# Causal masking in the stick-breaking attention scores: additive mask matmul replaced by a start marker in the suffix-product scan

A Trainium2 kernel in Tile, reviewed for correctness before it was run.

## The reference

~~~python
import jax, jax.numpy as jnp
from jax import lax
import numpy as np
D_MODEL = 1024
BATCH = 1
SEQ = 1024
DEPTH = 1
N_META = 16
BLOCK = 128
MIX_WIDTH = D_MODEL
HG_HEADS = 4
HG_DK = 128
HG_DV = (MIX_WIDTH // 2) // HG_HEADS
SB_HEADS = 8
SB_DH = (MIX_WIDTH // 2) // SB_HEADS
HG_KEY = HG_HEADS * HG_DK
HG_VAL = HG_HEADS * HG_DV
SB_W = SB_HEADS * SB_DH
IN_COLS = 2 * HG_KEY + 2 * HG_VAL + 3 * SB_W
D_FF = ((8 * D_MODEL // 3 + 127) // 128) * 128
RMS_EPS = 1e-6
kernel_name = "hymba_hgrn2_stickbreaking_macaron"
def rms_norm(x, gain):
    xf = x.astype(jnp.float32)
    y = xf * lax.rsqrt(jnp.mean(xf * xf, axis=-1, keepdims=True) + RMS_EPS)
    return (y * gain.astype(jnp.float32)).astype(x.dtype)
def swiglu(h, w_in, w_out):
    gu = h @ w_in
    g, u = jnp.split(gu, 2, axis=-1)
    return (jax.nn.silu(g) * u) @ w_out
def split_heads(t, n_heads):
    b, l, w = t.shape
    return t.reshape(b, l, n_heads, w // n_heads).transpose(0, 2, 1, 3)
def hgrn2(q_raw, f_raw, i_raw, g_raw, lb, out_gain, valid):
    b, L, _ = q_raw.shape
    n_chunks = L // BLOCK
    lbf = lb.astype(jnp.float32)
    z = f_raw.astype(jnp.float32)
    f = lbf + (1.0 - lbf) * jax.nn.sigmoid(z)
    vmask = valid[None, :, None]
    logf = jnp.where(vmask, jnp.log(f), 0.0)
    k = jnp.where(vmask, (1.0 - lbf) * jax.nn.sigmoid(-z), 0.0)
    q = jax.nn.silu(q_raw.astype(jnp.float32))
    v = i_raw.astype(jnp.float32)
    def to_chunks(t, n_heads):
        t = split_heads(t, n_heads)
        t = t.reshape(b, n_heads, n_chunks, BLOCK, t.shape[-1])
        return jnp.moveaxis(t, 2, 0)
    qc, kc, vc, lfc = (to_chunks(q, HG_HEADS), to_chunks(k, HG_HEADS),
                       to_chunks(v, HG_HEADS), to_chunks(logf, HG_HEADS))
    causal = jnp.tril(jnp.ones((BLOCK, BLOCK), dtype=bool))[:, :, None]
    def step(S, inp):
        qk, kk, vk, lf = inp
        bcum = jnp.cumsum(lf, axis=-2)
        o_inter = jnp.einsum('bhtd,bhdv->bhtv', qk * jnp.exp(bcum), S)
        diff = bcum[:, :, :, None, :] - bcum[:, :, None, :, :]
        decay = jnp.exp(jnp.where(causal, diff, -jnp.inf))
        attn = jnp.einsum('bhtd,bhsd,bhtsd->bhts', qk, kk, decay)
        o_intra = jnp.einsum('bhts,bhsv->bhtv', attn, vk)
        b_last = bcum[:, :, -1:, :]
        S_new = (jnp.exp(b_last[:, :, 0, :])[..., None] * S
                 + jnp.einsum('bhsd,bhsv->bhdv', kk * jnp.exp(b_last - bcum), vk))
        return S_new, o_inter + o_intra
    S0 = jnp.zeros((b, HG_HEADS, HG_DK, HG_DV), jnp.float32)
    _, ys = lax.scan(step, S0, (qc, kc, vc, lfc))
    o = jnp.moveaxis(ys, 0, 2).reshape(b, HG_HEADS, L, HG_DV).transpose(0, 2, 1, 3)
    o = rms_norm(o, out_gain.reshape(HG_HEADS, HG_DV)).reshape(b, L, HG_VAL)
    return o * jax.nn.silu(g_raw.astype(jnp.float32))
def stick_breaking(q_raw, k_raw, v_raw, q_gain, k_gain, valid):
    b, L, _ = q_raw.shape
    n_blocks = L // BLOCK
    q = rms_norm(split_heads(q_raw.astype(jnp.float32), SB_HEADS), q_gain)
    k = rms_norm(split_heads(k_raw.astype(jnp.float32), SB_HEADS), k_gain)
    v = split_heads(v_raw.astype(jnp.float32), SB_HEADS)
    scale = 1.0 / np.sqrt(SB_DH).astype(np.float32)
    kpos = jnp.arange(L, dtype=jnp.int32)
    qb = jnp.moveaxis(q.reshape(b, SB_HEADS, n_blocks, BLOCK, SB_DH), 2, 0)
    starts = jnp.arange(n_blocks, dtype=jnp.int32) * BLOCK
    def block(args):
        qblk, start = args
        qpos = start + jnp.arange(BLOCK, dtype=jnp.int32)
        z = jnp.einsum('bhqd,bhkd->bhqk', qblk, k) * scale
        allowed = (kpos[None, :] < qpos[:, None]) & valid[None, :]
        log_beta = jnp.where(allowed, jax.nn.log_sigmoid(z), -jnp.inf)
        log_keep = jnp.where(allowed, jax.nn.log_sigmoid(-z), 0.0)
        suffix = lax.cumsum(log_keep, axis=3, reverse=True) - log_keep
        w = jnp.exp(log_beta + suffix)
        return jnp.einsum('bhqk,bhkd->bhqd', w, v)
    out = lax.map(block, (qb, starts))
    out = jnp.moveaxis(out, 0, 2).reshape(b, SB_HEADS, L, SB_DH)
    return out.transpose(0, 2, 1, 3).reshape(b, L, SB_W)
def setup_inputs(seed: int = 0) -> dict:
    key = jax.random.key(seed)
    ks = jax.random.split(key, 16)
    f32 = jnp.float32
    nrm = lambda k, shape, s: jax.random.normal(k, shape, f32) * s
    gain = lambda k, shape: 1.0 + 0.02 * jax.random.normal(k, shape, f32)
    return {
        "x": jax.random.normal(ks[0], (BATCH, SEQ, D_MODEL), f32),
        "meta_tokens": nrm(ks[1], (N_META, D_MODEL), 1.0),
        "ffn1_norm": gain(ks[2], (DEPTH, D_MODEL)),
        "ffn1_w_in": nrm(ks[3], (DEPTH, D_MODEL, 2 * D_FF), D_MODEL ** -0.5),
        "ffn1_w_out": nrm(ks[4], (DEPTH, D_FF, D_MODEL), D_FF ** -0.5),
        "mix_norm": gain(ks[5], (DEPTH, D_MODEL)),
        "w_in": nrm(ks[6], (DEPTH, D_MODEL, IN_COLS), D_MODEL ** -0.5),
        "hgrn_lb_logits": nrm(ks[7], (DEPTH + 1, HG_KEY), 0.5),
        "hgrn_out_norm": gain(ks[8], (DEPTH, HG_VAL)),
        "sb_q_norm": gain(ks[9], (DEPTH, SB_DH)),
        "sb_k_norm": gain(ks[10], (DEPTH, SB_DH)),
        "w_out": nrm(ks[11], (DEPTH, MIX_WIDTH, D_MODEL), MIX_WIDTH ** -0.5),
        "ffn2_norm": gain(ks[12], (DEPTH, D_MODEL)),
        "ffn2_w_in": nrm(ks[13], (DEPTH, D_MODEL, 2 * D_FF), D_MODEL ** -0.5),
        "ffn2_w_out": nrm(ks[14], (DEPTH, D_FF, D_MODEL), D_FF ** -0.5),
    }
def reference(x, meta_tokens, ffn1_norm, ffn1_w_in, ffn1_w_out, mix_norm, w_in,
              hgrn_lb_logits, hgrn_out_norm, sb_q_norm, sb_k_norm, w_out,
              ffn2_norm, ffn2_w_in, ffn2_w_out):
    b = x.shape[0]
    pad = (-N_META) % BLOCK
    meta = jnp.broadcast_to(meta_tokens.astype(x.dtype)[None], (b, N_META, D_MODEL))
    h = jnp.concatenate([jnp.zeros((b, pad, D_MODEL), x.dtype), meta, x], axis=1)
    Lp = h.shape[1]
    valid = jnp.arange(Lp, dtype=jnp.int32) >= pad
    lb_all = jnp.cumsum(jax.nn.softmax(hgrn_lb_logits.astype(jnp.float32), axis=0), axis=0)
    for l in range(DEPTH):
        h = h + 0.5 * swiglu(rms_norm(h, ffn1_norm[l]), ffn1_w_in[l], ffn1_w_out[l])
        u = rms_norm(h, mix_norm[l]) @ w_in[l]
        hq, hf, hi, hg, sq, sk, sv = jnp.split(
            u, np.cumsum([HG_KEY, HG_KEY, HG_VAL, HG_VAL, SB_W, SB_W])[:6].tolist(), axis=-1)
        o_hg = hgrn2(hq, hf, hi, hg, lb_all[l], hgrn_out_norm[l], valid)
        o_sb = stick_breaking(sq, sk, sv, sb_q_norm[l], sb_k_norm[l], valid)
        o = jnp.concatenate([o_hg, o_sb], axis=-1).astype(h.dtype)
        h = h + o @ w_out[l]
        h = h + 0.5 * swiglu(rms_norm(h, ffn2_norm[l]), ffn2_w_in[l], ffn2_w_out[l])
    return h[:, pad + N_META:, :]
_drawn_inputs = setup_inputs
def setup_inputs(seed=0):
    import zlib
    import numpy as np
    out = dict(_drawn_inputs(seed))
    spreads = {}
    factors = {'meta_tokens': 3.144,
     'ffn1_norm': 5.987,
     'mix_norm': 3.866,
     'hgrn_lb_logits': 2.742,
     'hgrn_out_norm': 24.694,
     'sb_q_norm': 31.146,
     'sb_k_norm': 29.159,
     'ffn2_norm': 21.654}
    for name, (base, spread) in spreads.items():
        noise = np.random.default_rng([zlib.crc32(name.encode()), seed]).standard_normal(out[name].shape)
        drawn = base * np.exp(spread * noise) if base else spread * noise
        out[name] = __import__('jax').numpy.asarray(drawn.astype(out[name].dtype))
    for name, factor in factors.items():
        out[name] = (out[name] * factor).astype(out[name].dtype)
    return out
~~~

## The kernel before

This version passed the check below.

Parts that the change does not touch are left out, as marked.

~~~python
from contextlib import ExitStack
from itertools import chain, islice
import numpy as np
import concourse.bacc as _bacc
import concourse.bass as bass
import concourse.tile as tile
from concourse import mybir
from concourse.bass_utils import run_bass_kernel_spmd
F32 = mybir.dt.float32
F32R = mybir.dt.float32r
BF16 = mybir.dt.bfloat16
U8 = mybir.dt.uint8
AF = mybir.ActivationFunctionType
ALU = mybir.AluOpType
PSUM = bass.MemoryType.PSUM
DRAM = bass.MemoryType.DRAM
P = 128
D = 1024
KT = D // P
SEQ = 1024
META = 16
T = META + SEQ
D_FF = 2816
EPS = 1e-6
HALVES = [(META, 512), (META + 512, 512)]
CHUNKS = [(META + 512, 512), (0, 264), (264, 264)]
PIECES = [(0, 264), (264, 264), (528, 256), (784, 256)]
LEVELS = [1, 2, 4, 8, 16, 32, 64]
NEG = -1e30
# ... lines 30 to 38 left out
class Block:
# ... lines 40 to 42 left out
    def pool(self, name, bufs=1, space=None, ctx=None, side=None):
# ... lines 44 to 48 left out
        return (ctx or self.ctx).enter_context(
            self.tc.tile_pool(name=name, bufs=bufs, **kw)
        )
    def column(self, src, n, name):
        t = self.const.tile([P, n], F32, name=name)
        self.loads.append((t, src.rearrange("(k p) -> p k", p=P)))
        return t
    def setup(self):
# ... lines 57 to 59 left out
        c.tile([P, 240], F32, name="base")
        self.pool("edge", side="right").tile([P, 504], F32, name="edge")
        self.dram = self.pool("scratch", space=DRAM)
        self.ident = c.tile([P, P], F32, name="ident")
        nc.vector.memset(self.ident, 1.0)
        nc.gpsimd.affine_select(
            out=self.ident, in_=self.ident, pattern=[[-1, P]],
            compare_op=ALU.is_equal, fill=0.0, base=0, channel_multiplier=1,
        )
        self.ones_d = c.tile([P, P], F32, name="ones_d")
        nc.vector.memset(self.ones_d, 1.0 / D)
        self.eps = c.tile([P, 1], F32, name="eps")
        nc.vector.memset(self.eps, EPS)
        nc.scalar.activation(c.tile([P, 1], F32, name="root"), self.eps, AF.Sqrt)
# ... lines 74 to 79 left out
        self.qg, self.kg, self.qg8 = (c.tile([P, 1], F32, name=x) for x in ("qg", "kg", "qg8"))
# ... lines 81 to 84 left out
        self.mx, self.lb, self.lbc = (c.tile([P, 4], F32, name=x) for x in ("mx", "lb", "lbc"))
        self.ident_b, self.neg_b = (c.tile([P, P], BF16, name=x) for x in ("ident_b", "neg_b"))
        self.masks = c.tile([P, len(LEVELS), P], U8, name="masks")
        self.ss = c.tile([P, 9, 2], F32, name="ss_x")
        self.ng1 = c.tile([P, KT], F32, name="ng1")
# ... lines 90 to 100 left out
    def masks_blank(self, sd):
        nc = self.nc
        nc.vector.memset(sd, 1.0)
        nc.vector.tensor_copy(self.ident_b, self.ident)
        nc.vector.memset(self.neg_b, 0.0)
    def masks_cut(self, sd):
        nc = self.nc
        nc.gpsimd.affine_select(
            out=self.neg_b, in_=self.neg_b, pattern=[[-1, P]],
            compare_op=ALU.is_gt, fill=NEG, base=0, channel_multiplier=1,
        )
        for i, n in enumerate(LEVELS):
            nb = P // (2 * n)
            for h in range(2):
                v = sd[:, i, :].rearrange("s (b h r) -> s b h r", h=2, r=n)[:, :, h, :]
                at = n * (1 - h)
                nc.gpsimd.affine_select(
                    out=v, in_=v, pattern=[[-2 * n, nb], [0, n]],
                    compare_op=ALU.is_ge, fill=0.0, base=-at, channel_multiplier=1,
                )
                nc.gpsimd.affine_select(
                    out=v, in_=v, pattern=[[2 * n, nb], [0, n]],
                    compare_op=ALU.is_gt, fill=0.0, base=at + n, channel_multiplier=-1,
                )
    def weights(self, name, raw, split, ctx, on_vector=False):
        self.wp = self.pool(name, ctx=ctx)
        self.raw_bufs, self.w_bufs, self.split_on_vector = raw, split, on_vector
        self.w_tags = "wh", "wl"
    def split_ahead(self, pool, groups):
        nc = self.nc
        def load(views):
            raws = []
            for v in views:
                t = self.early_raw.tile([P, 512], F32, tag="raw", name="early", bufs=4)
# ... lines 135 to 137 left out
        def blocks():
            ahead = []
            for i, (views, makes) in enumerate(groups):
                if not ahead:
                    ahead.append(load(views))
                    yield None
# ... lines 144 to 152 left out
        for block in blocks():
# ... lines 154 to 156 left out
            if made:
                dst, src = made
                both = pool.tile([P, 2, 512], F32R, tag="both", name="both", bufs=3)
# ... lines 160 to 166 left out
    def quad_group(self, pool, w_in, col, dst):
# ... lines 168 to 173 left out
        def kept(name, op, x, y):
            t = s[name] = pool.tile([P, 512], F32, tag="sum", name="sum", bufs=2)
# ... lines 176 to 187 left out
    def split_w(self, view, parts=None):
        nc = self.nc
        n = int(np.prod(view.shape[1:]))
        if parts is not None:
            got = []
            for i, tag in enumerate(self.w_tags):
                t = self.wp.tile([P, n], F32R, tag=tag, name="w" + "hl"[i], bufs=self.w_bufs)
# ... lines 195 to 197 left out
        raw = self.wp.tile([P, n], F32, tag="raw", name="raw", bufs=self.raw_bufs)
        to = raw.rearrange("p (k f) -> p k f", k=view.shape[1]) if len(view.shape) == 3 else raw
        self.last_load = nc.sync.dma_start(to, view)
        hi = self.wp.tile([P, n], F32R, tag="wh", name="wh", bufs=self.w_bufs)
# ... lines 202 to 205 left out
        lo = self.wp.tile([P, n], F32R, tag="wl", name="wl", bufs=self.w_bufs)
        nc.vector.tensor_sub(lo, raw, hi.bitcast(F32))
        return hi, lo
    def col_tile(self, w, col):
        return self.split_w(
            w[:, col : col + P].rearrange("(k p) f -> p k f", p=P), self.parted.get(col)
        )
    def product(self, ps, w, xh, xl, c0, n, ks=None):
        nc = self.nc
        wh, wl = w
        nk = xh.shape[1]
        for k in ks or range(nk):
            s = slice(k * P, (k + 1) * P)
            xs = xh[:, k, c0 : c0 + n]
            nc.tensor.matmul(ps, wh[:, s], xs, start=k == 0, stop=False)
            nc.tensor.matmul(ps, wl[:, s], xs, start=False, stop=False)
            nc.tensor.matmul(
                ps, wh[:, s], xl[:, k, c0 : c0 + n], start=False, stop=k == nk - 1
            )
    def inv_rms_rows(self, acc, n, pool, pps, tag="nps"):
        nc = self.nc
        nr = -(-n // P)
        ps = pps.tile([P, nr], F32, tag=tag, name="nps")
# ... lines 229 to 234 left out
        r = pool.tile([P, nr], F32, tag="inv_rms", name="inv_rms", bufs=2)
# ... lines 236 to 242 left out
    def spread_rows(self, r, n, pool, pps, tag="nps"):
        nc = self.nc
        ps = pps.tile([P, n], F32, tag=tag, name="spread")
        for i in range(-(-n // P)):
            m = min(P, n - i * P)
            d = pool.tile([P, P], F32, tag="diag", name="diag", bufs=4)
            nc.vector.tensor_scalar(
                d[:m, :m], self.ident[:m, :m], r[:m, i : i + 1], float(D), ALU.mult, ALU.mult
            )
            nc.tensor.matmul(
# ... lines 253 to 255 left out
    def square(self, acc, hT, k, c0, n, pool, eng=None):
# ... lines 257 to 260 left out
        sq = pool.tile([P, n], F32, tag="nsq", name="nsq", bufs=4)
        nc.scalar.activation(sq, hT[:, k, c0 : c0 + n], AF.Square)
        (eng or nc.vector).tensor_add(acc, acc, sq)
    def normed(self, hT, gain, k, c, n, r):
        t = hT[:, k, c : c + n]
        self.nc.vector.scalar_tensor_tensor(t, t, gain[:, k : k + 1], r, ALU.mult, ALU.mult)
        return t
    def halve(self, pair, src, j):
# ... lines 269 to 279 left out
    def blocks_b(self, hT, gain, cs, n, r, ops, pool):
# ... lines 281 to 284 left out
        for j in range(4):
# ... lines 286 to 288 left out
            t2.append(pool.tile([P, n], F32, tag="nsq", name="t2", bufs=4))
# ... lines 290 to 304 left out
    def fast_in(self, ops, n, w_in, actD, openers, ev0, open_ev, feed=None, meta=None, spare=None,
# ... lines 306 to 310 left out
        def operand(src):
            hi = wp.tile([P, 4, P], F32R, tag="wh", name="wh", bufs=3)
            nc.scalar.copy(hi, src)
            lo = wp.tile([P, 4, P], F32R, tag="wl", name="wl", bufs=3)
# ... lines 315 to 317 left out
        def block(i, h, col):
            t = wp.tile([P, 4, P], F32, tag="raw", name="raw", bufs=self.in_bufs)
# ... lines 320 to 326 left out
        def made(x, op, y, turns):
            if turns == 2:
                t = self.early_raw.tile([P, 4, P], F32, tag="raw", name="s", bufs=4)
            else:
                t = wp.tile([P, 4, P], F32, tag="s", name="s", bufs=3)
# ... lines 332 to 334 left out
        def parted(src):
# ... lines 336 to 338 left out
            for i, tag in enumerate(tags):
                t = wp.tile([P, 4, P], F32R, tag=tag, name="w" + "hl"[i],
# ... lines 341 to 395 left out
        def quad(col, take, opened=None, turns=0, keep=None):
            w = weights(col, opened, turns)
            ps, ready = {}, []
            def go(bank, op, start):
                if start:
                    ps[bank] = pin.tile([P, n], F32, tag="q" + bank, name="q" + bank, bufs=2)
# ... lines 402 to 407 left out
            def first():
                p = go("a", "B11", True)
                p1 = keep if keep is not None else ev0.tile(
# ... lines 411 to 414 left out
            def kept(name, x, y):
                if feed and opened == "second":
                    t = wp.tile([P, n], F32, tag="s", name=name, bufs=3)
                else:
                    t = ev["p"].tile([P, n], F32, tag=name, name=name, bufs=1 if feed else 2)
# ... lines 420 to 452 left out
        def pair(f, opened=None):
            sg = {}
            kept = spare(f // 2) if opened and spare else (None, None, None)
            def tile_of(i, j):
                pool = ev0 if (i, j) == (0, 0) else ev["p"]
                sg[i, j] = kept[2] if (i, j) == (0, 0) and kept[2] is not None else pool.tile(
# ... lines 459 to 469 left out
            def up(i, j, ps, plus):
# ... lines 471 to 473 left out
                else:
                    u = ev["p"].tile([P, n], F32, tag="u", name="u", bufs=2)
# ... lines 476 to 484 left out
            def combined():
# ... lines 486 to 488 left out
                def made(x, y):
                    t = ev["p"].tile([P, n], F32, tag="t", name="t", bufs=self.t_bufs)
# ... lines 491 to 539 left out
    def fast_out(self, hT, cs, n, w_out, actD, ready, between=lambda a, q: None,
# ... lines 541 to 544 left out
        sk = op.tile([P, nq, 512], F32, name="sk")
        ak = op.tile([P, nq, 512], F32, name="ak")
# ... lines 547 to 549 left out
        def fresh():
            return ring.tile([P, 512], F32, tag="raw", name="raw", bufs=self.ring_bufs)
# ... lines 552 to 555 left out
        def right(key, n):
            t = ring.tile([P, n], F32, tag="act", name="act", bufs=self.act_bufs)
# ... lines 558 to 622 left out
        for bank, a, b, start, (i, j) in steps:
            if start:
                banks[bank] = [
                    pout.tile([P, n], F32, tag=f"{bank}{m}", name="o") for m in range(4)
# ... lines 627 to 682 left out
    def turned(self, rows, ks, banks):
        nc = self.nc
        ps = {k: self.pin.tile([P, 512], F32, tag="q" + x, name="xps", bufs=2)
# ... lines 686 to 692 left out
    def open_tokens(self, ops, opened, prepare, rows_at, ev, operands):
# ... lines 694 to 697 left out
        junk = [rp.tile([P, D], (BF16, U8)[i], name=f"junk{i}") for i in range(2)]
        order = [q for i in range(0, len(opened), 2) for _ in range(2) for q in opened[i : i + 2]]
        def rows_in(r0):
            got = []
            for i in range(4):
                row = rp.tile([P, D], F32, tag="row", name="row", bufs=8)
# ... lines 704 to 707 left out
        def apart(name, pool):
            return [pool.tile([P, 512], F32, name=f"{name}{j}") for j in range(4)]
# ... lines 710 to 712 left out
        b22 = [ev.tile([P, 512], F32, tag=x, name="b22", bufs=1 + (x == "t"))
               for x in ("t", "t", "sg01", "sg10")]
        sd = self.pool("sd", ctx=pools["masks"]).tile([P, len(LEVELS), P], F32, name="sd")
        kept = {}
        def spare(*ks):
            for k in ks:
                nc.scalar.mul((b11 + b21)[k], kept[k], g[k])
        def first(*ks):
            for k in ks:
                hi, lo = (t[:, k % 4, :] for t in ops[("B11", "B21")[k // 4]])
# ... lines 723 to 737 left out
        meta = rp.tile([META, D], F32, name="meta")
# ... lines 739 to 766 left out
        def turn_meta():
            ps = self.pin.tile([P, KT, META], F32, tag="qd", name="mps", bufs=2)
# ... lines 769 to 836 left out
    def meta_in(self, marks):
# ... lines 838 to 842 left out
        def finish():
            f, t = waiting.pop()
            ps = self.pin.tile([P, 4, 32], F32, tag="qd", name="mf", bufs=2)
# ... lines 846 to 853 left out
        def begin(col, blocks):
# ... lines 855 to 859 left out
            ps = self.pin.tile([P, P], F32, tag="qd", name="mq", bufs=2)
# ... lines 861 to 872 left out
            t = self.metas.tile([P, 2, P], F32, tag="mt", name="mt", bufs=2)[:, 0]
# ... lines 874 to 878 left out
    def turn_x(self, pool, xD):
        nc = self.nc
        places = [(r0, q) for r0 in [0, *range(META, T, P)] for q in range(2)]
        def load(i):
            r0, q = places[i]
            row = pool.tile([P, 512], F32, tag="xrow", name="xrow", bufs=1)
# ... lines 885 to 892 left out
        for i, (r0, q) in enumerate(places):
            t = pool.tile([P, 512], F32, tag="xt", name="xts", bufs=1)
            if r0 == 0:
                ps = self.pin.tile([P, 4, META], F32, tag="qd", name="xt", bufs=2)
# ... lines 897 to 916 left out
    def turn_back(self, pool, src, dst):
        nc, tc = self.nc, self.tc
        places = [(m, half) for half in range(2) for m in range(KT)]
        def load(i):
            m, half = places[i]
            t = pool.tile([P, 512], F32, tag="hcol", name="hcol", bufs=2)
# ... lines 923 to 936 left out
        for i, place in enumerate(places):
            t = pool.tile([P, 512], F32, tag="hrow", name="hrow", bufs=2)
# ... lines 939 to 944 left out
    def proj_bank(self, n):
        self.proj_tags.reverse()
        return self.pproj.tile([P, n], F32, tag=self.proj_tags[0], name="proj", bufs=1)
# ... lines 948 to 968 left out
    def hgrn_fill(self, xh, xl, pool, dst):
# ... lines 970 to 972 left out
        def staged(n):
            return pool.tile([P, 512], F32, tag="st", name="st", bufs=4)[:, :n]
# ... lines 975 to 1023 left out
    def level_bank(self, shape, name):
        self.level_banks = self.level_banks[::-1]
        tag = self.level_banks[0]
        return (self.pz if tag == "z" else self.po).tile(shape, F32, tag=tag, name=name)
    def hgrn_attend(self, h, pool, src, oH):
        nc = self.nc
        def tile_of(name, n):
            return pool.tile([P, n], F32, tag=name, name=name, bufs=3)
        QA, KB, F, vT = (tile_of(x, n) for x, n in (("QA", SEQ), ("KB", SEQ), ("F", SEQ), ("vT", T)))
        KM, FM, TM = (tile_of(x, META) for x in ("KM", "FM", "TM"))
# ... lines 1034 to 1042 left out
        vm, kms = (
            pool.tile([META, P], F32, tag=x, name=x, bufs=3) for x in ("vm", "kms")
# ... lines 1045 to 1086 left out
        def level(i, n):
# ... lines 1088 to 1094 left out
            kp = pool.tile([P, 4 * P], F32, tag="KP", name="KP", bufs=2)
# ... lines 1096 to 1127 left out
        km = self.ptr.tile([P, P], F32, tag="tr", name="km")
# ... lines 1129 to 1131 left out
        for q in range(2):
            ps = self.ptr.tile([P, 4, P], F32, tag="tr", name="knp")
# ... lines 1134 to 1141 left out
        S = F.rearrange("p (c d) -> p c d", d=P)
        ps = self.ptr.tile([P, P], F32, tag="tr", name="s0")
        nc.tensor.matmul(ps, kms, vm, start=True, stop=True)
        nc.vector.tensor_copy(S[:, 0, :], ps)
        for q in range(2):
            ps = self.ptr.tile([P, 4, P], F32, tag="tr", name="up")
# ... lines 1148 to 1180 left out
        for half, on in enumerate(outs):
            ps = self.ptr.tile([P, 4, P], F32, tag="tr", name="onp")
# ... lines 1183 to 1195 left out
    def sb_project(self, p, xh, xl, pool, mix, dst):
        nc = self.nc
        vT = pool.tile([P, T], F32, tag="vTs", name="vTs", bufs=2)
        kT = pool.tile([P, T + META], F32, tag="kT", name="kT", bufs=2)
        nc.gpsimd.memset(kT[:, T:], 1.0)
        qT = pool.tile([P, SEQ], F32, tag="qT", name="qT", bufs=2)
# ... lines 1202 to 1229 left out
    def put_split(self, dst, k, s, t, pool, gain=None):
# ... lines 1231 to 1234 left out
        hi = pool.tile([P, n], F32R, tag="ohi", name="ohi", bufs=bufs)
        lo = pool.tile([P, n], F32R, tag="olo", name="olo", bufs=bufs)
        if gain is None:
            nc.scalar.copy(hi, t)
            nc.gpsimd.tensor_sub(lo, t, hi.bitcast(F32))
        else:
            nc.scalar.mul(hi, t, gain[:, 0:1])
            nc.vector.scalar_tensor_tensor(
                lo, t, gain[:, 0:1], hi.bitcast(F32), ALU.mult, ALU.subtract
            )
        eng.dma_start(dst[k, :, 0, s], hi.bitcast(F32))
        eng.dma_start(dst[k, :, 1, s], lo.bitcast(F32))
    def sb_v(self, p, vT, mix, vD):
        nc = self.nc
        yield 0, 6000
        for c0, nb, m in ((META, 16, 32), (META + 512, 16, 32), (0, 1, META)):
            y = mix.tile([P, nb, 32], F32, tag="vt", name="vt", bufs=2)
# ... lines 1252 to 1255 left out
            t = mix.tile([P, nb, 2, 32], F32R, tag="vhl", name="vhl", bufs=2)
# ... lines 1257 to 1269 left out
    def sb_qk(self, p, qT, kT, pool, mix, dst):
        nc = self.nc
        ss, other = (
            pool.tile([P, 65], F32, tag=x, name=x, bufs=2) for x in ("sbs", "sbo")
        )
        nat = pool.tile([P, 65, 32], F32, tag="nat", name="nat", bufs=2)
        rows = [(qT, 0, 0, 16), (qT, 512, 16, 16), (kT, 0, 32, 16), (kT, 512, 48, 17)]
        for src, c0, b0, nb in rows:
            y = nat[:, b0 : b0 + nb]
            nc.vector.transpose(y.rearrange("p b d -> p (b d)"), src[:, c0 : c0 + 32 * nb])
            sq = pool.tile([P, 17, 32], F32, tag="sq4", name="sq4", bufs=2)[:, :nb]
# ... lines 1281 to 1290 left out
        for _, _, b0, nb in rows:
            y = nat[:, b0 : b0 + nb]
            nc.gpsimd.tensor_mul(
                y, y, ss[:, b0 : b0 + nb].unsqueeze(2).broadcast_to([P, nb, 32])
            )
        yield 0, 6000
# ... lines 1297 to 1304 left out
    def flip(self, src, spans):
        ps = self.ptr.tile([P, len(spans), P], F32, tag="tr", name="flip")
        for j, (s0, m) in enumerate(spans):
            self.nc.tensor.transpose(ps[:m, j, :], src[:, s0 : s0 + m], self.ident)
        return ps
    def sb_jobs(self, keys, fetch, pool):
# ... lines 1311 to 1315 left out
        def load(p, hh):
            rows = slice(64 * hh, 64 * hh + 64)
            qs = fetch.tile([P, SEQ], F32R, tag="qs", name="qs", bufs=2)
            ks = [fetch.tile([P, T], F32R, tag=f"ks{i}", name="ks", bufs=2) for i in range(2)]
            for i in range(2):
                part = slice(64 * i, 64 * i + 64)
                nc.sync.dma_start(qs.bitcast(F32)[part], qD[p, rows, i])
                for j in range(2):
                    nc.sync.dma_start(ks[j].bitcast(F32)[part], kD[p, rows, j])
            return qs, ks
        def load_v(p, hh):
            v = fetch.tile([P, 9, P], F32R, tag="v", name="v", bufs=2)
# ... lines 1328 to 1334 left out
        def job(p, hh, qs, ks, v, b0):
            sigs, acc, wm, wu = [], [], [], []
            score, turn, value = [], [], []
            for bi in range(2):
                score += self.sb_scores(pool, qs, ks, b0 + bi, sigs)
            def unit(u, bi):
                if bi == 0 or b0 == 4 * u - 1:
                    wu.append([
                        pool.tile([P, 4, 256], F32R, tag=f"wu{i}", name="wu", bufs=3)
# ... lines 1344 to 1348 left out
            def meta():
                wm.extend(kept["wm"][0])
                kept["wm"].reverse()
                ps = self.ptr.tile([META, 2, P], F32, tag="tr", name="flip")
                for bi in range(2):
                    nc.tensor.transpose(ps[:, bi, :], sigs[bi][:, :META], self.ident)
                self.sb_parts([t[:META] for t in wm], ps)
            for bi in range(2):
# ... lines 1357 to 1360 left out
            def values(j):
                if j == 0:
                    acc.append(self.po.tile([P, 256], F32, tag="o", name="oacc"))
# ... lines 1364 to 1367 left out
                else:
                    c = slice(128, 256) if j == b0 + 1 else slice(0, 256)
                    w = [t[:, j % 4, c] for t in wu[j // 4]]
                    vj = v[:, 1 + j]
                end = j == b0 + 2
                nc.tensor.matmul(o[:, c], vj, w[0], start=j == 0, stop=False,
                                 skip_group_check=True)
                nc.tensor.matmul(o[:64, c], vj[:, :64], w[1], start=False, stop=end,
                                 skip_group_check=True)
                if end:
                    self.sb_out(p, hh, b0, o, kept, pool, oD)
            for j in range(b0 + 3):
                value.append((240, lambda j=j: values(j)))
            return score, turn, value
        kept["wm"] = [[fetch.tile([P, 2, P], F32R, name=f"wm{j}{i}") for i in range(2)]
# ... lines 1383 to 1395 left out
        for i, (p, hh) in enumerate(heads):
            qs, ks = ahead
            if i:
                v = load_v(p, hh)
            for b0 in (0, 6, 2, 4):
                if b0 == 2 and i + 1 < len(heads):
                    ahead = load(*heads[i + 1])
                yield job(p, hh, qs, ks, v, b0)
    def sb_out(self, p, hh, b0, o, kept, pool, oD):
        nc = self.nc
        if hh == 0 and b0 == 0:
            kept["o"] = pool.tile([P, SEQ], F32, tag="ot", name="ot")
        s = slice(b0 * P, b0 * P + 256)
        t = pool.tile([P, 256], F32, tag="olow", name="olow", bufs=2)
# ... lines 1410 to 1417 left out
    def sb_scores(self, pool, qs, ks, b, sigs):
# ... lines 1419 to 1425 left out
        def piece(s0, n):
            last = s0 + n == nk
            if last:
                keep = pool.tile([P, nk + 1], F32, tag="keep", name="keep", bufs=3)
                sig = pool.tile([P, nk], F32, tag="sig", name="sig", bufs=6)
                nc.gpsimd.memset(keep[:, nk : nk + 1], 1.0)
                kept.append(keep)
                sigs.append(sig)
            keep, sig = kept[0], sigs[-1]
            z = self.pz.tile([P, n], F32, tag="z", name="z")
            nc.tensor.matmul(z, q, ks[0][:, s0 : s0 + n], start=True, stop=False)
            nc.tensor.matmul(z, q, ks[1][:, s0 : s0 + n], start=False, stop=not last)
            if last:
                nc.tensor.matmul(
                    z[:, n - P :], self.ident_b, self.neg_b, start=False, stop=True
                )
            nc.scalar.activation(keep[:, s0 : s0 + n], z, AF.Sigmoid, scale=-1.0)
            nc.scalar.activation(sig[:, s0 : s0 + n], z, AF.Sigmoid)
            first, end = max(s0, 1), nk + 1 if last else s0 + n
            kv = keep[:, first:end][:, ::-1]
            nc.vector.tensor_tensor_scan(
                out=kv, data0=kv, data1=self.idle.broadcast_to([P, end - first]),
                initial=1.0 if last else keep[:, end : end + 1],
                op0=ALU.mult, op1=ALU.bypass,
            )
            if s0 == 0:
                nc.gpsimd.tensor_mul(sig, sig, keep[:, 1 : nk + 1])
        return [
            (n * 0.84, lambda s0=s0, n=n: piece(s0, n))
            for s0 in reversed(range(0, nk, size)) for n in [min(size, nk - s0)]
        ]
    def rows_tile(self, k0, m):
# ... lines 1458 to 1461 left out
    def mix_out(self, k0, plan, o, ws, hD, hT, pool):
        nc = self.nc
        def part(m, half, k, kept):
            c0, n = HALVES[half]
            if k == 0:
                kept["w"] = ws.pop(m) if m in ws else self.rows_tile(k0, m)
                if not k0:
                    ws[m] = kept["w"]
                kept["ps"] = self.pproj.tile([P, n], F32, tag="proj", name="wo")
            ps = kept["ps"]
            self.product(ps, kept["w"], *o[half], 0, n, [k])
            if k == 3:
                h = hT[:, m, c0 - META : c0 - META + n]
                if k0:
                    nc.scalar.copy(h, ps)
                    nc.gpsimd.dma_start(h, hD[m, :, c0 : c0 + n], accum_op=ALU.add)
                else:
                    nc.vector.tensor_add(h, ps, h)
                    nc.gpsimd.dma_start(self.h2D[m, :, 512 * half : 512 * half + 512], h)
        for m, half in plan:
            kept = {}
            for k in range(4):
                yield 650, lambda a=(m, half, k, kept): part(*a)
    def braid(self, jobs, fill, share, turn, value):
        waiting = []
        owed = 0.0
        at = 0
        while True:
            job = next(jobs, None)
            for lag, steps in zip((0.0, turn, value), job or ()):
                total, done = sum(t for t, _ in steps), 0.0
                for t, f in steps:
                    waiting.append((at + lag + (done + t / 2) / total, t, f))
                    done += t
            if not waiting:
                break
            now = [x for x in waiting if x[0] < at + 1]
# ... lines 1499 to 1501 left out
            while owed > 0:
                step = next(fill, None)
                if step is None:
                    break
# ... lines 1506 to 1510 left out
            at += 1
    def weave(self, fill, streams=(), total=0.0, work=0.0, brief=False, steady=False):
        clock = spent = done = 0.0
        live = [[(9000 + 5000 * i) * brief, s, i] for i, s in enumerate(streams)]
# ... lines 1515 to 1517 left out
        while live or filling:
            if work:
                live.sort(key=lambda e: (max(e[0] - clock, 0.0), e[2]))
            else:
                live.sort(key=lambda e: e[0])
            if join is not None and any(e is join for e in ended):
                join = None
            ready = bool(live) and live[0][0] <= clock
            even = not work or spent * work <= (done + 6000) * total
            behind = steady and spent * work <= done * total
            if filling and join is None and (behind or not ready and (even or not live)):
                step = next(fill, None)
                if step is None:
                    if brief:
                        return
                    filling = False
                elif isinstance(step, tuple):
                    if step[0] == "start":
                        live.append([clock, step[1], 0])
                    elif not any(e is step[1] for e in ended):
                        join = step[1]
                else:
# ... lines 1540 to 1542 left out
            entry = live[0]
            clock = max(clock, entry[0])
            step = next(entry[1], None)
            if step is None:
# ... lines 1547 to 1552 left out
    def run(self):
        nc, tc, a = self.nc, self.tc, self.a
        self.setup()
        hD = self.dram.tile([KT, P, T], F32, name="hD")
        qD = self.dram.tile([4, P, 2, SEQ], F32, name="qD")
        kD = self.dram.tile([4, P, 2, T], F32, name="kD")
        vD = self.dram.tile([4, 2, 32, 36, P], F32, name="vD")
        oD = self.dram.tile([4, P, 2, SEQ], F32, name="oD")
        hgD = {x: self.dram.tile([4, P, T if x in "vfk" else SEQ], F32, name=f"hg_{x}")
               for x in "vfkqg"}
        self.parted, self.parted2 = {}, {}
        xD = self.dram.tile([KT, P, T], F32, name="xD")
# ... lines 1565 to 1568 left out
        act1D = {
            (q, x): self.dram.tile([P, n], F32, name=f"act1{q}{x}")
            for q in pairs for x in names
        }
        with ExitStack() as c0:
            with ExitStack() as c1:
                cm = ExitStack()
                self.metas = self.pool("metas", ctx=cm, side="right")
                self.xm = self.metas.tile([P, KT, 32], F32, name="xm")
                self.actm = self.metas.tile([P, D_FF // P, 32], F32, name="actm")
                self.sgm = self.metas.tile([P, 2, META], F32, name="sgm")
                self.metas.tile([P, 32], F32, name="even")
                nc.gpsimd.memset(self.xm, 0.0)
                nc.gpsimd.memset(self.actm, 0.0)
                with tc.manual_schedule(engines={nc.tensor.engine}), ExitStack() as c2:
                    ev0 = self.pool("ev10", ctx=c2)
# ... lines 1585 to 1592 left out
                    def operands(pool, names):
                        for x in names:
                            ops[x] = [pool.tile([P, 4, n], F32R, name=f"{x}{i}") for i in range(2)]
# ... lines 1596 to 1599 left out
                    def ahead_of_time(pool):
# ... lines 1601 to 1603 left out
                        for col in [2560, 3072, 2048]:
                            t = self.parted[col] = self.dram.tile([P, 2, D], F32, name=f"win{col}")
# ... lines 1606 to 1611 left out
                        for k0 in (4, 0):
                            for m in range(KT):
                                t = self.dram.tile([P, 2, 512], F32, name=f"wout{k0}{m}")
# ... lines 1615 to 1620 left out
                        for i in range(2):
                            for col in (2 * i * P, D_FF + 2 * i * P):
                                dst = [self.dram.tile([P, 2, 512], F32, name=f"w2in{col}{x}")
# ... lines 1624 to 1630 left out
                    def spare(q):
                        if q == 0:
                            return None, None, None
                        t = self.ahead.tile([P, 2, n], F32R, tag="both", name="both", bufs=3)
                        t = t.bitcast(F32)
                        sg = None
                        if q > 1:
                            sg = self.ahead.tile([P, n], F32, tag="sum", name="sum", bufs=2)
# ... lines 1639 to 1648 left out
                    def taken(at, step=True):
                        marks[at.ins.engine] = at.ins
                        if not step:
                            return
                        seen.append(at)
# ... lines 1654 to 1681 left out
                with tc.manual_schedule(engines={nc.tensor.engine}), ExitStack() as c2:
# ... lines 1683 to 1685 left out
                    self.parts = {
                        x: parts.tile([P, 8, 512], F32R, name=x) for x in ("w", "t")
# ... lines 1688 to 1694 left out
                    hT = ph.tile([P, KT, T], F32, name="hT")
# ... lines 1696 to 1698 left out
                    def norm_steps(t0, banks, engines, wait, turn):
                        acc = pn.tile([P, n], F32, tag="nacc", name="nacc", bufs=2)
# ... lines 1701 to 1710 left out
                        rs = pn.tile([P, n], F32, tag="spread", name="rs", bufs=1)
                        nc.scalar.copy(rs, ps)
                        yield
                        for k in range(KT):
                            t = pn.tile([P, n], F32, tag="nt", name="nt", bufs=2)
# ... lines 1716 to 1738 left out
                    def meta(step, q, blocks):
                        banks_at = {"A12": {0: "x3"}, "S3": {0: "y2", 1: "y3"}, "A22": {}}
                        if step not in banks_at:
                            return
                        held.extend((i, j, q, t) for (i, j), t in blocks.items())
# ... lines 1744 to 1747 left out
                        for i, j, at, t in sorted(held, key=lambda x: x[0]):
                            new = at == 0 and i in banks_at[step]
                            if new:
                                banks[i] = self.pout.tile(
# ... lines 1752 to 1757 left out
                        if q == last_q and step in ("A12", "S3"):
                            t = pn.tile([P, P], F32, tag="m0", name="m0", bufs=2)
# ... lines 1760 to 1764 left out
                        if step == "A22" and q == 5:
                            meta_add(0, self.pout.tile([P, 4, 32], F32, tag="y2", name="m"))
                    def meta_add(i, ps):
                        nc.tensor.transpose(
                            ps.rearrange("p m t -> p (m t)"), sums[i], self.ident
                        )
                        h = hT[:, 4 * i : 4 * i + 4, :META]
                        nc.vector.scalar_tensor_tensor(
                            h, ps[:, :, :META], 0.5, h, ALU.mult, ALU.add
                        )
                    def meta_norm(bank):
                        h = hT[:, :, :META]
                        sq = pn.tile([P, KT, META], F32, tag="m0", name="msq", bufs=2)
                        nc.scalar.activation(sq, h, AF.Square)
                        s = pn.tile([P, META], F32, name="ms")
# ... lines 1780 to 1787 left out
                        t = pn.tile([P, KT, META], F32, tag="m0", name="mn", bufs=2)
                        nc.vector.tensor_mul(
                            t, h, s.unsqueeze(1).broadcast_to([P, KT, META])
                        )
                        nc.vector.tensor_mul(
                            t, t, self.gm.unsqueeze(2).broadcast_to([P, KT, META])
                        )
                        xh, xl = hat
# ... lines 1796 to 1800 left out
                    def ready(step):
                        if step == "S3":
                            op_ctx.close()
                            px = self.pool("xhat1", ctx=c1)
                            hat.extend(
                                px.tile([P, KT, T], F32R, name=x) for x in ("xh", "xl")
# ... lines 1807 to 1842 left out
                    sums[1] = pn.tile([P, P], F32, tag="m0", name="m0", bufs=2)
                    nc.scalar.copy(sums[1], banks[1])
                    pout_ctx.close()
                    self.pproj = self.pool("pproj", 1, PSUM, c1)
                    self.proj_tags = ["proj0", "proj1"]
                    self.pn = self.pool("pn", 1, PSUM, c2)
# ... lines 1849 to 1851 left out
                    def early_bank(name, ci, tag):
                        m = CHUNKS[ci][1]
                        ps = self.early[name][ci] = (
                            pe.tile([P, m], F32, tag=tag, name="proj") if tag
# ... lines 1856 to 1858 left out
                    def project_early(ci, *plan):
                        t0, m = CHUNKS[ci]
                        banks = [early_bank(name, ci, tag) for name, _, tag in plan]
                        for k in range(KT):
                            for ps, (_, w, _) in zip(banks, plan):
                                self.product(ps, w, xh, xl, t0, m, [k])
                            if k == 3:
                                yield
                    last = norms[2]
                    for _ in range(4):
                        next(last)
                    wk, wv, wq = early_w
                    self.early_w = wq
                    key = project_early(0, ("k", wk, None))
                    next(key)
                    meta_add(1, pe.tile([P, 4, 32], F32, tag="e3", name="m"))
                    normed = meta_norm(lambda: pe.tile([P, META], F32, tag="e4", name="m"))
# ... lines 1876 to 1878 left out
                    next(value)
                    next(last)
                    drain(value)
                    drain(normed)
                    next(last)
                    query = project_early(0, ("q", wq, "e0"))
                    drain(query)
                    drain(last)
                    drain(project_early(1, ("k", wk, "e1"), ("v", wv, "e2")))
                    drain(project_early(2, ("k", wk, "e3"), ("v", wv, "e4")))
# ... lines 1889 to 1913 left out
                with tc.manual_schedule(engines={nc.tensor.engine}):
# ... lines 1915 to 1921 left out
                    with ExitStack() as c2:
# ... lines 1923 to 1925 left out
                        self.idle = self.pproj.tile([P, 1], F32, tag=tag, name="idle", bufs=1)
                        nc.vector.memset(self.idle, 0.0)
# ... lines 1928 to 1933 left out
                    self.wide = hg.tile([P, 5, 512], U8, name="wide")
# ... lines 1935 to 1952 left out
            self.h2D = self.dram.tile([KT, P, SEQ], F32, name="h2D")
            h2R = self.dram.tile([SEQ, D], F32, name="h2R")
            ph = self.pool("h2")
            hT = ph.tile([P, KT, SEQ], F32, tag="h2", name="hT2", bufs=1)
            (cA, n), (cB, _) = ((0, 512), (512, 512))
            actD = {
                (q, x): self.dram.tile([P, n], F32, name=f"act{q}{x}")
# ... lines 1960 to 1962 left out
            def operands(pool, names):
                for o in names:
                    ops[o] = [pool.tile([P, 4, n], F32R, name=f"{o}{i}") for i in range(2)]
            with tc.manual_schedule(engines={nc.tensor.engine}), ExitStack() as cx:
                with ExitStack() as c1:
# ... lines 1968 to 1971 left out
                    oH.extend([ho.tile([P, 4, 512], F32R, name=f"oH{x}{i}") for i in range(2)]
                              for x in range(2))
                    self.pproj = self.pool("pproj2", 2, PSUM, c1)
                    def from_dram(half):
                        got = [[], []]
                        for k in range(4):
                            for i in range(2):
                                t = self.pool_o.tile([P, 512], F32R, tag="o", name="oT", bufs=16)
# ... lines 1980 to 2012 left out
                    sums = [px.tile([P, n], F32, tag="nacc", name="nacc", bufs=2) for _ in "ab"]
# ... lines 2014 to 2026 left out
                    self.first_w = [[px.tile([P, 4, P], F32R, name=f"w0{x}") for x in "hl"]]
# ... lines 2028 to 2053 left out
                def after_opened():
                    back.append(self.turn_back(self.pool("hturn", ctx=cx), self.h2D, h2R))
                    both = ph.tile([P, 16, n], F32R, tag="h2", name="parts", bufs=1)
# ... lines 2057 to 2075 left out
            with tc.manual_schedule(engines={nc.tensor.engine}), ExitStack() as c1:
                self.ring = self.pool("ring", ctx=c1, side="right")
                hR = self.pool("h3", ctx=c1).tile([P, SEQ // P, D], F32, name="hR")
# ... lines 2079 to 2083 left out
                def between(step, q):
                    if (step, q) in loads:
# ... lines 2086 to 2089 left out
                        )
                self.ring_bufs, self.act_bufs, self.apart = 6, 6, False
                self.fast_out(
                    hR, (cA, cB), n, a["ffn2_w_out"][0], actD, lambda step: None, between, rows=True
                )
NAMES = [
# ... lines 2096 to 2099 left out
def kernel(**inputs):
    nc = _bacc.Bacc("TRN2", target_bir_lowering=False, num_devices=1,
                    dynamic_dma_scratch_size=4096)
    arrays = {n: np.ascontiguousarray(inputs[n]) for n in NAMES}
    ins = {
        n: nc.dram_tensor(
# ... lines 2106 to 2109 left out
    out = nc.dram_tensor("out_0_dram", (1, SEQ, D), F32, kind="ExternalOutput").ap()
# ... lines 2111 to 2115 left out
~~~

## The change

The version drops the bf16 identity-times-mask matmul that added -1e30 to the masked half of the diagonal key block. The suffix-product scan over `keep` now starts from 0 in the last piece and takes a maximum with a marker row, which lifts the running product to 1 at each query's own column. Every column at or after the query then gets weight zero through `keep`, and earlier columns get the usual product. This saves one TensorE instruction per query block and two constant tiles. The marker sits in the PSUM bank that held the idle operand.

~~~diff
--- before.py
+++ after.py
@@ -25,9 +25,8 @@
 HALVES = [(META, 512), (META + 512, 512)]
 CHUNKS = [(META + 512, 512), (0, 264), (264, 264)]
 PIECES = [(0, 264), (264, 264), (528, 256), (784, 256)]
 LEVELS = [1, 2, 4, 8, 16, 32, 64]
-NEG = -1e30
 def drain(gen):
     for _ in gen:
         pass
 class Blocks:
@@ -56,9 +55,9 @@
     def setup(self):
         nc, a = self.nc, self.a
         self.loads = []
         self.const = c = self.pool("const")
-        c.tile([P, 240], F32, name="base")
+        c.tile([P, 368], F32, name="base")
         self.pool("edge", side="right").tile([P, 504], F32, name="edge")
         self.dram = self.pool("scratch", space=DRAM)
         self.ident = c.tile([P, P], F32, name="ident")
         nc.vector.memset(self.ident, 1.0)
@@ -82,9 +81,8 @@
             s = slice(64 * h, 64 * h + 64)
             self.loads.append((self.qg[s], a["sb_q_norm"].rearrange("a d -> d a")))
             self.loads.append((self.kg[s], a["sb_k_norm"].rearrange("a d -> d a")))
         self.mx, self.lb, self.lbc = (c.tile([P, 4], F32, name=x) for x in ("mx", "lb", "lbc"))
-        self.ident_b, self.neg_b = (c.tile([P, P], BF16, name=x) for x in ("ident_b", "neg_b"))
         self.masks = c.tile([P, len(LEVELS), P], U8, name="masks")
         self.ss = c.tile([P, 9, 2], F32, name="ss_x")
         self.ng1 = c.tile([P, KT], F32, name="ng1")
         nc.scalar.dma_start(*self.loads.pop(0))
@@ -100,16 +98,10 @@
         nc.vector.tensor_sub(mx, l0, l1)
     def masks_blank(self, sd):
         nc = self.nc
         nc.vector.memset(sd, 1.0)
-        nc.vector.tensor_copy(self.ident_b, self.ident)
-        nc.vector.memset(self.neg_b, 0.0)
     def masks_cut(self, sd):
         nc = self.nc
-        nc.gpsimd.affine_select(
-            out=self.neg_b, in_=self.neg_b, pattern=[[-1, P]],
-            compare_op=ALU.is_gt, fill=NEG, base=0, channel_multiplier=1,
-        )
         for i, n in enumerate(LEVELS):
             nb = P // (2 * n)
             for h in range(2):
                 v = sd[:, i, :].rearrange("s (b h r) -> s b h r", h=2, r=n)[:, :, h, :]
@@ -1433,21 +1425,18 @@
                 sigs.append(sig)
             keep, sig = kept[0], sigs[-1]
             z = self.pz.tile([P, n], F32, tag="z", name="z")
             nc.tensor.matmul(z, q, ks[0][:, s0 : s0 + n], start=True, stop=False)
-            nc.tensor.matmul(z, q, ks[1][:, s0 : s0 + n], start=False, stop=not last)
-            if last:
-                nc.tensor.matmul(
-                    z[:, n - P :], self.ident_b, self.neg_b, start=False, stop=True
-                )
+            nc.tensor.matmul(z, q, ks[1][:, s0 : s0 + n], start=False, stop=True)
             nc.scalar.activation(keep[:, s0 : s0 + n], z, AF.Sigmoid, scale=-1.0)
             nc.scalar.activation(sig[:, s0 : s0 + n], z, AF.Sigmoid)
             first, end = max(s0, 1), nk + 1 if last else s0 + n
             kv = keep[:, first:end][:, ::-1]
             nc.vector.tensor_tensor_scan(
-                out=kv, data0=kv, data1=self.idle.broadcast_to([P, end - first]),
-                initial=1.0 if last else keep[:, end : end + 1],
-                op0=ALU.mult, op1=ALU.bypass,
+                out=kv, data0=kv, data1=self.begin[:, : end - first] if last
+                else self.begin[:, :1].broadcast_to([P, end - first]),
+                initial=0.0 if last else keep[:, end : end + 1],
+                op0=ALU.mult, op1=ALU.max if last else ALU.bypass,
             )
             if s0 == 0:
                 nc.gpsimd.tensor_mul(sig, sig, keep[:, 1 : nk + 1])
         return [
@@ -1922,10 +1911,11 @@
                     with ExitStack() as c2:
                         self.att.append(self.pool("att1", ctx=c2))
                         tag = self.proj_tags[0]
                         self.proj_tags = [self.proj_tags[1]] * 2
-                        self.idle = self.pproj.tile([P, 1], F32, tag=tag, name="idle", bufs=1)
-                        nc.vector.memset(self.idle, 0.0)
+                        self.begin = self.pproj.tile([P, 512], F32, tag=tag, name="begin", bufs=1)
+                        nc.vector.memset(self.begin, 0.0)
+                        nc.vector.tensor_copy(self.begin[:, 1 : P + 1], self.ident[:, ::-1])
                         self.braid(jobs, islice(columns, 76), 1.22, 2.0, 3.0)
                     cf.close()
                     self.proj_tags[0] = tag
                     hg_ctx = ExitStack()
~~~

## The check

The check is the build for the chip, then a run in the instruction-level simulator with its race detector on. The run must end, and the outputs must be finite and agree with the reference within bounds. The ways it can end:

A. it passes
B. a data race: two accesses to the same memory (SBUF, PSUM or DRAM) that nothing orders, a PSUM bank conflict among them
C. a semaphore race: a wait that different increments can meet, or an increment or clear that is not ordered with a wait and can change what the wait sees
D. deadlock or hang: instructions wait on each other for ever, whether the build finds the cycle, the simulator stops, or the run times out
E. NaN or inf turns up in an output or on the way
F. wrong values: finite, but they differ from the reference by more than the check allows
G. a read of memory that was never written or still holds another tile's data, or an access out of bounds
H. the build refuses the kernel: no space, an operand or instruction that the hardware rules do not allow, or a check of the builder such as low-precision accumulation
I. the chip stops the program with an error

## The review, before the run

**Scan indices (least trust).** In the last piece `end = nk + 1` and the view is reversed, so scan step t handles column nk - t.

`tensor_copy(self.begin[:, 1 : P + 1], self.ident[:, ::-1])` gives `begin[p, 1+i] = ident[p, 127-i]`. Partition p therefore holds its single 1 at index 128 - p. That step is column nk - 128 + p, which is the query's own key d.

- For columns above d the state is max(keep·0, 0) = 0.
- At d the state is max(0, 1) = 1.
- Below d it is keep·state, and max with 0 changes nothing because a sigmoid is not negative.

The weight is `sig[s] * keep[s+1]`. At s = d-1 the factor is 1. At s = d it is keep'[d+1] = 0. This matches the strict `kpos < qpos`.

Edge p = 127: the marker is at index 1, and step 0 gives max(1·0, 0) = 0 in column nk, so column nk-1 is masked. Edge p = 0: the marker is at index 128, column nk-128, so all earlier columns stay allowed.

**Do the 129 steps fit the last piece?** The old code wrote `z[:, n - P :]` with a 128-wide operand, so the last n was already at least 128.
- With s0 > 0 the scan has n + 1 ≥ 129 steps.
- With s0 = 0 (for example nk = 144) it has nk = 144 steps.

The handoff `initial=keep[:, end : end + 1]` reads a column no higher than nk - 128. That column has passed the marker in every partition.

**Width of `begin`.** It has 512 columns. A width of 513 would need a last piece with n = 512 and s0 > 0, so nk would be a multiple of 512. nk is 16 + 128(b+1), which runs 144, 272, … 1040, so this never happens. The line that sets `size` is hidden, but n ≤ 512 follows from the one-bank z tile.

**Uninitialised reads.** `memset(self.begin, 0.0)` covers the whole tile before the copy. The non-last scans read only `begin[:, :1]`, which is 0 and bypassed. `keep[:, nk]` is still memset to 1.0.

**PSUM slot.** A [P, 512] F32 tile is exactly one 2 KiB bank. It takes the same tag and place as `idle`. `self.proj_tags = [self.proj_tags[1]] * 2` keeps the fill off that bank during `braid`. The tag is restored only after `braid` returns, so later tiles wait on release of `begin`.

**Ordering.** The memset, copy and scans are tile accesses on VectorE, so Tile orders copy after memset and scan after copy. Nothing else touches the bank. TensorE loses one instruction and gains no dependency.

**Operand rules.** Only `data1` is in PSUM; `data0` and the pointer initial are in SBUF. The Trainium skill's "PSUM — Partial Sum Buffer" page allows VectorE one PSUM tensor input and 4-byte writes, and both hold. Reversed views were already used for `kv`. `max` as the second scan operator is new, but it is an ordinary ALU operator.

**Accumulation group.** z now has `start=True` on the first matmul and `stop=True` on the second, over the same n columns. That closes the group properly.

**Unmasked sigmoids.** The masked columns of `sig` are now finite nonzero values. They are cleared by `tensor_mul(sig, sig, keep[:, 1 : nk + 1])`, which covers the full width at s0 == 0. The transposes come in later braid steps, after that product. A saturated z still gives a sigmoid of 0 or 1, so no 0·inf can arise.

**SBUF layout.** The two bf16 [128, 128] tiles took 256 bytes each per partition. `base` grows by 128 floats, which is 512 bytes. The const pool's total is unchanged, and earlier tiles move by an aligned 512 bytes.

**Residual risk.** A hidden line could still name `idle`, `ident_b`, `neg_b` or `NEG`, or the builder could reject this operator pair. Every visible use has been removed.

Chances: A 90%, B 1%, C 0.5%, D 1.5%, E 0.5%, F 3%, G 1%, H 2%, I 0.5%.

Forecast: A

## The result

The version passed the check. It also gave the right result on a Trainium2 chip.

## Which parts matter

Each of these was run through the same check:

- the change without its part at lines 1447 to 1927 (from `out=kv, data0=kv, data1=self.idle.broadcast_to([P, end - first]),`) of the kernel before: gave wrong values ("output 0 (1, 1024, 1024): relative error 1.097e-01 (under 2e-2 is asked for); farthest at (0, 66, 838): 173.80593872070312 for 64.84175109863281")

## Why

The change moves the causal mask of the diagonal block out of the scores and into the suffix-product scan. The run with that half left out shows how much rests on it.

**What the partial run shows.** With the mask matmul gone and the scan kept as `initial=1.0 if last else keep[:, end : end + 1]` over `self.idle`, the output had relative error 1.097e-01 against the 2e-2 asked for. By the code, nothing then hides the columns at and after the query in the diagonal block. Their `sig` values keep nonzero weight, and their `keep` factors also shrink the product for earlier keys. So the rewritten scan supplies the mask.

**Marker index.** The last piece runs over `keep[:, first:end][:, ::-1]` with `end = nk + 1`, so step t handles column nk - t. `tensor_copy(self.begin[:, 1 : P + 1], self.ident[:, ::-1])` puts partition p's 1 at index 128 - p. That is column nk - 128 + p, the query's own key d.

- Above d the state is max(keep · 0, 0) = 0.
- At d it is max(0, 1) = 1.
- Below d it is the plain product, since max with 0 does not change a non-negative number.

`tensor_mul(sig, sig, keep[:, 1 : nk + 1])` then gives key d a factor 0 and key d-1 a factor 1. In the version before, the -1e30 drove the masked `keep` to 1, so the product also stood at 1 at column d. The values for earlier keys agree.

**Slips that would break it (not run).**

- Copying to `begin[:, :P]` would put the marker at column d + 1. The query would then weight its own key.
- An unreversed `ident` would put it at column nk - 1 - p, right for no query, since 2p = 127 has no whole solution.
- `initial=1.0` with the marker kept would still give 1 at column d, but key d and the keys after it would carry nonzero weight.

**Pieces before the last.** They read `self.begin[:, :1]` with `ALU.bypass` and start from `keep[:, end : end + 1]`. The last piece holds at least the 128 diagonal columns, so that handoff column lies at or below d for every query.

**Width and fill.** The tile is [P, 512], one 2 KiB bank. A last piece of 512 columns with s0 > 0 would need 513 steps. It would also need nk to be a multiple of 512, while nk is 16 + 128(b + 1). `memset(self.begin, 0.0)` comes before the copy, so no scan reads an unwritten byte.

**Bank and order.** `begin` takes the tag that `idle` had. `self.proj_tags = [self.proj_tags[1]] * 2` sends projection fill to the other tag until `braid` returns. Memset, copy and scans are all on VectorE and follow tracked tile accesses.

**Accumulation and space.** `stop=True` moved to the second matmul, which covers the same n columns as the first. Two bf16 [P, P] tiles gave back 512 bytes per partition, and `base` grew by 512.

**Not settled.** The partial run removed scan and marker together. It does not show which ingredient matters most, nor whether the `base` growth was needed.

## On a chip

This version also gave the right result on a Trainium2 chip. Two rules of the chip bear on a PSUM operand of VectorE: the Trainium skill's "PSUM — Partial Sum Buffer" page says a second PSUM tensor input reads as zeros with no error, and that two engines in one bank and quadrant at the same time collide. Here the code gives the scan a single PSUM input, `data1`, and keeps TensorE's fill off that bank.

## The review in hindsight

The forecast was right. The deciding step was the index count: `begin[p, 1+i] = ident[p, 127-i]`, hence a marker at step 128 - p, hence column nk - 128 + p. The edge rows p = 127 and p = 0 were worked out as well. The step after it, from `keep` to the shifted product `sig[s] * keep[s+1]`, settled the strict inequality. The pass agrees with this count; the partial run shows that without the new scan and marker the output is wrong, but does not test the index itself.

One statement was looser than the rest. "The transposes come in later braid steps, after that product" leans on the lag argument 2.0 of `braid` and was not counted out. It now carries more weight, since masked `sig` columns stay nonzero until that product. The change left the order of those steps alone, and the earlier version needed the same product before the transposes, so the conclusion stood.

## What to carry to other kernels

When a mask moves from the scores into a scan, write down which column each scan step handles, place the marker by number, and carry it through any shifted read that follows. Check the first and last partition and the handoff to the next piece. When one half of such a change removes the old mask, the other half has to carry all of it: here the removal without the new scan gave a relative error of 1.097e-01.
